# A change to a kernel

A Trainium2 kernel in Tile for eight cores. Each change is traced through the code before it is run; then its result is given, and at the end why.

## The inputs

From the reference program:

~~~python
D_MODEL = 1024
BATCH = 1
SEQ = 512
DEPTH = 2
N_MIXERS = 2
N_Q_HEADS = 8
N_KV_HEADS = 2
HEAD_DIM = D_MODEL // N_Q_HEADS
Q_PER_KV = N_Q_HEADS // N_KV_HEADS
ROT_DIM = HEAD_DIM // 4
ROPE_THETA = 500000.0
WINDOW = 128
BLOCK = 128
D_RNN = 3 * D_MODEL // 2
N_RNN_BLOCKS = 16
RNN_BLOCK_W = D_RNN // N_RNN_BLOCKS
CONV_W = 4
CONV_LEFT = 2
LRU_C = 8.0
D_FF = 4 * D_MODEL
DN_ALPHA = (2.0 * DEPTH) ** 0.25
DN_BETA = (8.0 * DEPTH) ** -0.25
LN_EPS = 1e-5
ADA_INIT = 0.5
N_ATTN_LAYERS = (DEPTH + N_MIXERS - 1) // N_MIXERS
N_RNN_LAYERS = DEPTH // N_MIXERS
kernel_name = "hybrid_swa_rglru_adaln_deepnorm_encoder"
_drawn_inputs = setup_float32
def setup_float32(seed: int = 0) -> dict:
    key = jax.random.key(0)
    ks = jax.random.split(key, 24)
    nrm = lambda k, shape, s: jax.random.normal(k, shape, jnp.float32) * s
    u = jax.random.uniform(ks[17], (N_RNN_LAYERS, 2, D_RNN), jnp.float32, 0.9, 0.999)
    s_lam = u ** (1.0 / LRU_C)
    lam = jnp.log(s_lam) - jnp.log1p(-s_lam)
    return {
        "x": nrm(ks[0], (BATCH, SEQ, D_MODEL), 1.0),
        "c": nrm(ks[1], (BATCH, D_MODEL), 1.0),
        "ada_w": nrm(ks[2], (DEPTH, 2, D_MODEL, 3 * D_MODEL), ADA_INIT * D_MODEL ** -0.5),
        "ada_b": nrm(ks[3], (DEPTH, 2, 3 * D_MODEL), 0.01),
        "ln_g": 1.0 + nrm(ks[4], (DEPTH, 2, D_MODEL), 0.02),
        "ln_b": nrm(ks[5], (DEPTH, 2, D_MODEL), 0.02),
        "attn_w_in": nrm(ks[6], (N_ATTN_LAYERS, D_MODEL, (N_Q_HEADS + 2 * N_KV_HEADS) * HEAD_DIM), D_MODEL ** -0.5),
        "attn_w_out": nrm(ks[7], (N_ATTN_LAYERS, N_Q_HEADS * HEAD_DIM, D_MODEL), DN_BETA * (N_Q_HEADS * HEAD_DIM) ** -0.5),
        "attn_sinks": nrm(ks[8], (N_ATTN_LAYERS, N_Q_HEADS), 1.0),
        "rnn_w_in": nrm(ks[9], (N_RNN_LAYERS, D_MODEL, 2 * D_RNN), D_MODEL ** -0.5),
        "rnn_conv_w": nrm(ks[10], (N_RNN_LAYERS, CONV_W, D_RNN), CONV_W ** -0.5),
        "rnn_conv_b": nrm(ks[11], (N_RNN_LAYERS, D_RNN), 0.01),
        "rnn_w_a": nrm(ks[12], (N_RNN_LAYERS, 2, N_RNN_BLOCKS, RNN_BLOCK_W, RNN_BLOCK_W), RNN_BLOCK_W ** -0.5),
        "rnn_b_a": nrm(ks[13], (N_RNN_LAYERS, 2, D_RNN), 0.01),
        "rnn_w_x": nrm(ks[14], (N_RNN_LAYERS, 2, N_RNN_BLOCKS, RNN_BLOCK_W, RNN_BLOCK_W), RNN_BLOCK_W ** -0.5),
        "rnn_b_x": nrm(ks[15], (N_RNN_LAYERS, 2, D_RNN), 0.01),
        "rnn_lam": lam,
        "rnn_w_out": nrm(ks[16], (N_RNN_LAYERS, D_RNN, D_MODEL), DN_BETA * D_RNN ** -0.5),
        "mlp_w1": nrm(ks[18], (DEPTH, D_MODEL, D_FF), D_MODEL ** -0.5),
        "mlp_w2": nrm(ks[19], (DEPTH, D_FF, D_MODEL), DN_BETA * D_FF ** -0.5),
    }
def setup_float32(seed=0):
    import zlib
    import numpy as np
    out = dict(_drawn_inputs(seed))
    spreads = {}
    factors = {'attn_sinks': 8.0, 'rnn_conv_b': 3.113, 'rnn_b_a': 64.0, 'rnn_b_x': 30.086}
    for name, (base, spread) in spreads.items():
        noise = np.random.default_rng([zlib.crc32(name.encode()), seed]).standard_normal(out[name].shape)
        drawn = base * np.exp(spread * noise) if base else spread * noise
        out[name] = __import__('jax').numpy.asarray(drawn.astype(out[name].dtype))
    for name, factor in factors.items():
        out[name] = (out[name] * factor).astype(out[name].dtype)
    return out
def setup_inputs():
    return {k: jnp.asarray(v).astype(jnp.bfloat16) for k, v in setup_float32(0).items()}
~~~

## The kernel

This version passes the check below. Parts that the changes do not touch are left out, as marked.

~~~python
import numpy as np
import ml_dtypes
import concourse.bass as bass
from concourse import mybir
BF = mybir.dt.bfloat16
F32 = mybir.dt.float32
AF = mybir.ActivationFunctionType
OP = mybir.AluOpType
AX = ("core_a", "core_b", "hbm")
GROUPS = [list(range(8))]
ALPHA = 4.0 ** 0.25
EPS = 1e-5
NEG = -1e30
# ... lines 14 to 30 left out
    mask = np.full((8, 128, 384), NEG, np.float32)
    cs = np.zeros((8, 32, 896), np.float32)
# ... lines 33 to 47 left out
    const = np.zeros((128, 160), np.float32)
# ... lines 49 to 54 left out
def kernel(tc, ins, outs):
# ... lines 56 to 60 left out
    V, S, P, T = nc.vector, nc.scalar, nc.gpsimd, nc.tensor
    with tc.sbuf_pool(name="w", bufs=1) as wp, tc.sbuf_pool(name="a", bufs=1) as ap, \
            tc.psum_pool(name="ps", bufs=8) as pp:
        def ps(dt=F32, n=512):
            return pp.tile([128, n], dt, name="ps", tag="ps")
        M0 = ap.tile([128, 8, 3], F32, name="M0")
        M1 = ap.tile([128, 8, 3], F32, name="M1")
        M2 = ap.tile([128, 8, 6], F32, name="M2")
        hx = [[ap.tile([128, 8, 8, 32], BF, name=f"hx{i}{x}") for x in range(2)] for i in range(2)]
        ad = [[ap.tile([128, 8, 4, 32], BF, name=f"ad{x}{q}") for q in range(2)] for x in range(2)]
        yall = [ap.tile([96, 8, 64], BF, name=f"yall{b}") for b in range(2)]
        MX = [[ap.tile([65, 8, 32], BF, name=f"MX{s}{x}") for x in range(2)] for s in range(3)]
# ... lines 73 to 77 left out
        def exchange(dst, src, acq=None, **kw):
            recv = sems.pop(0)
            inc = cc.remote_dma_broadcast_einops(dst, src, remote_sem=recv, **kw)
            t = cc.last_trigger
            cc.wait_inc(recv, inc, acquire=[dst if acq is None else acq])
            return t
        def gate(d, after):
            tc.add_manual_dep(d.ins, after.ins.name, DEP, reason="pace")
        pid = nc.sync.partition_id()
        va = ap.tile([20, 128], BF, name="va")
        vl = ap.tile([64, 128], BF, name="vl")
        vt2 = ap.tile([12, 96], BF, name="vt2")
        const = ap.tile([128, 160], BF, name="const")
        ident = const[:, 0:128]
        perm = const[0:32, 128:160]
        aw = wp.tile([128, 4, 8, 384], BF, name="aw", tag="aw")
        aw_src = ins["ada_w"].rearrange("l h (k p) n -> (l h) p k n", p=128)
        xw = ap.tile([128, 3, 1024], BF, name="xw", tag="ti8")
        xo = ap.tile([64, 1024], BF, name="xo", tag="zg0")
        x2 = ins["x"].rearrange("b s d -> (b s) d")
        win_off = nc.s_assert_within(pid >> 2, 0, 1) * 128
        cs = ap.tile([32, 896], BF, name="cs", tag="zg1")
        mask = ap.tile([128, 384], BF, name="mask")
        wkv = wp.tile([128, 8, 512], BF, name="wkv")
        wq = wp.tile([128, 8, 1024], BF, name="wq", tag="wq")
        wo = wp.tile([128, 8, 1024], BF, name="wo", tag="wo")
        win_src = ins["attn_w_in"].rearrange("l (k p) n -> p (l k) n", p=128)
        wo_src = ins["attn_w_out"].rearrange("l (k p) n -> p (l k) n", p=128)
        w1 = [wp.tile([128, 8, 512], BF, name="w1a")]
        w2 = [wp.tile([128, 4, 1024], BF, name="w2a")]
        w1_src = ins["mlp_w1"].rearrange("l (k p) n -> l p k n", p=128)
        w2_src = ins["mlp_w2"].rearrange("l (k p) n -> l p k n", p=128)
        ri = wp.tile([128, 8, 2, 192], BF, name="ri")
        ri_src = ins["rnn_w_in"].rearrange("l (k p) (g n) -> p (l k) g n", p=128, g=2)
        wa = wp.tile([97, 2, 2, 2, 96], BF, name="wa")
        ro_src = ins["rnn_w_out"].rearrange("l (k p) n -> p (l k) n", p=96)
        dcw = ap.tile([97, 8, 96], BF, name="dcw")
        sk8 = ap.tile([128, 8], BF, name="sk8")
        nc.sync.dma_start(out=aw[:, 0], in_=aw_src[0])
        nc.scalar.dma_start(out=va[0:8, :], in_=ins["c"].rearrange("b (k p) -> (b k) p", p=128))
        nc.scalar.dma_start(out=const[:], in_=const_d[:])
# ... lines 119 to 137 stand in the diff
        V.memset(ones[:], 1.0 / 1024)
# ... lines 139 to 160 stand in the diff
        V.tensor_copy(vec[:], pv[:, 0:20])
        th = ap.tile([128, 8], F32, name="th")
        S.activation(th[:], vec[:, 0:8], AF.Tanh, scale=0.5)
        hc = ap.tile([128, 8], F32, name="hc")
        V.tensor_scalar(hc[:], vec[:, 0:8], 0.5, None, op0=OP.mult)
        sc = ap.tile([128, 8], BF, name="sc")
        V.scalar_tensor_tensor(sc[:], th[:], 1.0, hc[:], op0=OP.add, op1=OP.mult)
        def ada_gemv(i, dst):
            pt = ps()
            for j in range(3):
                for k in range(8):
                    T.matmul(pt[:, j:j + 1], aw[:, i, k, j * 128:(j + 1) * 128], sc[:, k:k + 1],
                             start=(k == 0), stop=(k == 7))
            V.tensor_tensor(dst, pt[:, 0:3], vec[:, 8 + 3 * i:11 + 3 * i], op=OP.add)
        m0s = ap.tile([128, 3], F32, name="m0s")
# ... lines 176 to 181 stand in the diff
            for c2 in range(2):
                c = cp * 2 + c2
                for i in range(3):
                    T.transpose(px[:, c2 * 512 + i * 128:c2 * 512 + (i + 1) * 128],
                                xw[:, i, c * 128:(c + 1) * 128], ident)
            pxs.append(px)
        pxo = ps(BF, 1024)
        for c in range(8):
            T.transpose(pxo[:, c * 64:(c + 1) * 64], xo[:, c * 128:(c + 1) * 128], const[0:64, 0:64])
        Ms = [ap.tile([128, 24], F32, name=f"M{s}c") for s in range(4)]
        P1 = [ap.tile([128, 24], F32, name=f"P1{s}") for s in range(4)]
        Av = [ap.tile([128, 8], F32, name=f"A{s}") for s in range(4)]
        Bv = [ap.tile([128, 8], F32, name=f"B{s}") for s in range(4)]
        GA = [ap.tile([128, 8], F32, name=f"GA{s}") for s in range(4)]
        V.tensor_copy(Ms[0][:], M0[:].rearrange("p r j -> p (r j)"))
        V.tensor_scalar(P1[0][:], Ms[0][:], 1.0, None, op0=OP.add)
        hT = ap.tile([128, 8, 384], BF, name="hT", tag="aa8")
# ... lines 199 to 206 left out
        for c in range(8):
            sca, shf = P1[0][:, 8 + c:9 + c], Ms[0][:, c:c + 1]
            V.tensor_scalar(ho[:, c, :], pxo[:, c * 64:(c + 1) * 64], sca, shf, op0=OP.mult, op1=OP.add)
        ax = [ap.tile([128, 8, 32], F32, name=f"ax{x}") for x in range(2)]
        for x in range(2):
            S.activation(ax[x][:], pxo[:, 0:512].rearrange("p (c t) -> p c t", c=8)[:, :, 32 * x:32 * x + 32], AF.Copy, scale=ALPHA)
        kT = ap.tile([128, 2, 384], BF, name="kT", tag="gl0")
        for g in range(2):
            pk = ps()
# ... lines 216 to 235 stand in the diff
                T.matmul(pq[:, h * 64:(h + 1) * 64], wq[:, k, h * 128:(h + 1) * 128], ho[:, k, :],
                         start=(k == 0), stop=(k == 7))
        qT = ap.tile([128, 8, 64], BF, name="qT", tag="hs1")
        qf = qT[:].rearrange("p h t -> p (h t)")
        S.activation(qf, pq[:], AF.Copy, scale=128.0 ** -0.5)
        pr = ps()
        T.matmul(pr[0:32, :], perm, qf[0:32, :], start=True, stop=True)
        t1 = ap.tile([32, 8, 64], F32, name="rq1", tag="rt", bufs=2)
# ... lines 244 to 252 stand in the diff
        mx = ap.tile([128, 4], F32, name="mx")
        nm = ap.tile([128, 4], F32, name="nm")
        sm = ap.tile([128, 4], F32, name="sm")
        es = ap.tile([128, 4], F32, name="es")
# ... lines 257 to 295 stand in the diff
        V.tensor_copy(lnv[:], pvl[:, 0:64])
        gs = lambda s: lnv[:, 8 * s:8 + 8 * s]
        bs = lambda s: lnv[:, 32 + 8 * s:40 + 8 * s]
        ag = ap.tile([128, 32], F32, name="ag")
        ab = ap.tile([128, 32], F32, name="ab")
# ... lines 301 to 310 left out
        def bc(a):
            return a.unsqueeze(2).to_broadcast([128, 8, 32])
        def bt(a):
            return a.unsqueeze(1).to_broadcast([128, 8, 32])
        def t32(name, bufs=2):
            return ap.tile([128, 8, 32], F32, name=name, tag="f2", bufs=3)
        axA = [ap.tile([128, 8, 32], F32, name=f"axA{x}") for x in range(2)]
        AR = [ap.tile([128, 8, 32], F32, name=f"AR{x}") for x in range(2)]
        R2 = [ap.tile([128, 32], F32, name=f"R2{x}") for x in range(2)]
        def half(a, x):
            return a.rearrange("p (c h t) -> p c h t", c=8, h=2)[:, :, x, :]
        def send(s, x, p3, mul, add):
            t = t32("hvt")
            V.tensor_tensor(t[:], p3, mul, op=OP.mult)
            hv = ap.tile([128, 8, 32], BF, name="hv", bufs=2)
            V.tensor_tensor(hv[:], t[:], add, op=OP.add)
            dst = hx[s % 2][x]
            return exchange(dst[:].rearrange("p r c t -> p r (c t)"), hv[:].rearrange("p c t -> p (c t)"),
                            repeat="R p f -> S p R f")
        def ln_v(x, p3, mul, add):
            t = t32("vt")
            V.tensor_tensor(t[:], p3, mul, op=OP.mult)
            v = ap.tile([128, 8, 32], BF, name="v", bufs=2)
            V.tensor_tensor(v[:], t[:], add, op=OP.add)
            sq = ap.tile([128, 8, 32], BF, name="sq", bufs=2)
            S.activation(sq[:], v[:], AF.Square)
            return v, sq
        def ln_stat(v, sq):
            pst = ps()
            for c in range(8):
                T.matmul(pst[:, 0:32], ones[:], v[:, c, :], start=(c == 0), stop=(c == 7))
            for c in range(8):
                T.matmul(pst[:, 32:64], ones[:], sq[:, c, :], start=(c == 0), stop=(c == 7))
            return pst
        def ln_var(x, pst):
            m2 = ap.tile([128, 32], F32, name="m2", bufs=2)
            S.activation(m2[:], pst[:, 0:32], AF.Square)
            ve = ap.tile([128, 32], F32, name="ve", bufs=2)
            V.tensor_tensor(ve[:], pst[:, 32:64], m2[:], op=OP.subtract)
            V.tensor_scalar(ve[:], ve[:], 0.0, EPS, op0=OP.max, op1=OP.add)
            V.reciprocal(R2[x][:], ve[:])
            rs = ap.tile([128, 32], F32, name="rs", bufs=2)
            return ve, rs
        def ln_post(s, x, v, pst):
            ve, rs = ln_var(x, pst)
            ms = msr[s][x]
            S.activation(ms[0:1, :], pst[0:1, 0:32], AF.Copy)
            S.activation(ms[32:33, :], ve[32:33, :], AF.Sqrt)
# ... lines 359 to 370 stand in the diff
        def make_bw(i, rhs, n, name):
# ... lines 372 to 380 stand in the diff
        def w1_k(l, x, m):
            if m == 0:
                gT[x] = ap.tile([128, 4, 256], BF, name=f"gT{x}")
            pg = ps()
            for k in range(8):
                mm = T.matmul(pg[:, 0:256], w1[l][:, k, m * 128:(m + 1) * 128], hx[0][x][:, :, k, :], start=(k == 0), stop=False)
            return pg
        def w1_b(l, x, m, pg):
            mm = T.matmul(pg[:, 0:256], BW[l][:, m * 128:(m + 1) * 128], MX[2 * l][x][:].rearrange("p r t -> p (r t)"),
                          start=False, stop=True)
            rl = ap.tile([128, 256], BF, name="rl", bufs=2)
            S.activation(rl[:], pg[:, 0:256], AF.Relu)
            V.tensor_tensor(gT[x][:, m, :], rl[:], rl[:], op=OP.mult)
            return mm
        def w1_pair(l, x, m):
            a = w1_k(l, x, m)
# ... lines 397 to 402 stand in the diff
            py = ps()
            for m in range(4):
                mm = T.matmul(py[:, 0:256], w2[l][:, m, c * 128:(c + 1) * 128], gT[x][:, m, :], start=(m == 0), stop=(m == 3))
            g1 = P1[2 * l + 1][:, 16 + c:17 + c]
            pyv = py[:, 0:256].rearrange("p (s t) -> p s t", s=8)
            dst = asr[x, c // 4][:, :, c % 4, :]
            if c % 2 == 0:
                S.activation(dst, pyv, AF.Copy, scale=g1)
            else:
                V.tensor_scalar(dst, pyv, g1, None, op0=OP.mult)
            if c % 4 == 3:
                q = c // 4
                exchange(ad[x][q][:].rearrange("p r c t -> p r (c t)"), asr[x, q][:].rearrange("p r c t -> p r (c t)"),
                         rearrange="R p S f -> S p R f")
            return mm
        def rs_sum(x):
            py = ps()
            for q in range(2):
                for r in range(8):
# ... lines 422 to 459 stand in the diff
            mm = w2_c(0, 0, c)
        for g in range(2):
# ... lines 462 to 472 stand in the diff
        set_ab(1, 2)
# ... lines 474 to 497 stand in the diff
        send(1, 0, p3, AR[0][:], axA[0][:])
        v, sq = ln_v(0, p3, bt(R2[0][:]), ax[0][:])
        for c in range(2, 5):
            w2_c(0, 1, c)
        pst = ln_stat(v, sq)
        ln_post(1, 0, v, pst)
        for c in range(5, 8):
            w2_c(0, 1, c)
        ros = [wp.tile([96, 8, 1024], BF, name=f"ro{j}", tag=["wq", "wo"][j]) for j in range(2)]
# ... lines 507 to 514 left out
        def rnn_k(x, g, b):
            pz = ps()
            for k in range(8):
                T.matmul(pz[0:96, 0:256], ri[:, k, g, b * 96:(b + 1) * 96], hx[1][x][:, :, k, :], start=(k == 0), stop=False)
            return pz
        def rnn_b(x, g, b, pz):
            T.matmul(pz[0:96, 0:256], BW[2][:, g * 192 + b * 96:g * 192 + (b + 1) * 96], MX[1][x][:].rearrange("p r t -> p (r t)"),
                     start=False, stop=True)
# ... lines 523 to 529 stand in the diff
        p3 = rs_sum(1)
        trig = send(1, 1, p3, AR[1][:], axA[1][:])
        v, sq = ln_v(1, p3, bt(R2[1][:]), ax[1][:])
        rnn_b(0, 1, 0, rnn_k(0, 1, 0))
        pst = ln_stat(v, sq)
        ln_post(1, 1, v, pst)
        rnn_b(0, 1, 1, rnn_k(0, 1, 1))
        set_ab(0, 3)
        for j in range(2):
            gate(nc.sync.dma_start(out=ros[j][:], in_=ro_src[:, 8 * j:8 * j + 8, :]), trig)
        w12 = wp.tile([128, 8192], BF, name="w12", tag="aw")
        w1.append(w12[:, 0:4096].rearrange("p (k n) -> p k n", k=8))
# ... lines 542 to 549 stand in the diff
        def conv(b):
            pc = ps()
            for j in range(4):
                T.matmul(pc[0:96, :], dcw[:, j * 2 + b, :], zps[b][:, j:j + 512], start=(j == 0), stop=(j == 3))
            S.activation(xrs[b][0:96, :], pc[0:96, :], AF.Copy)
        def gates(b, d):
            pr = ps()
            T.matmul(pr[0:96, :], wa[:, 0, d, b, :], xrs[b][:], start=True, stop=True)
# ... lines 558 to 576 left out
        for b in range(2):
            for d in range(2):
# ... lines 579 to 588 left out
                V.scalar_tensor_tensor(ti, ti, 1.0, xrs[b][0:96, :], op0=OP.add, op1=OP.mult)
                V.scalar_tensor_tensor(ti, a, 1.0, ti, op0=OP.add, op1=OP.mult)
                tt[b, d] = (a, ti, tz)
            z = zg[b]
            z2 = ap.tile([96, 512], F32, name="z2", tag="rt", bufs=2)
            P.tensor_tensor(z2[:], z[:], z[:], op=OP.mult)
            P.tensor_scalar(z2[:], z2[:], 0.044715 * 0.7978845608028654, 0.7978845608028654, op0=OP.mult, op1=OP.add)
            P.tensor_tensor(z2[:], z2[:], z[:], op=OP.mult)
# ... lines 597 to 603 stand in the diff
                a, ti, tz = tt[b, d]
                S.activation(tz, tz, AF.Sqrt, scale=0.25)
                (V if d == 0 else P).tensor_tensor(ti, ti, tz, op=OP.mult)
                h = ap.tile([96, 512], BF, name="hs", tag=f"hs{2 * b + d}")
                if d == 0:
                    V.tensor_tensor_scan(h[:], a, ti, 0.0, op0=OP.mult, op1=OP.add)
                else:
                    V.tensor_tensor_scan(h[:, ::-1], a[:, ::-1], ti[:, ::-1], 0.0, op0=OP.mult, op1=OP.add)
                hs.append(h)
            V.tensor_tensor(hs[0][:], hs[0][:], hs[1][:], op=OP.add)
            yT = ap.tile([96, 512], BF, name=f"yT{b}", tag=["Pb", "vv"][b])
            V.tensor_tensor(yT[:], hs[0][:], gl[b][:], op=OP.mult)
            exchange(yall[b][:], yT[:].rearrange("p (s t) -> p s t", s=8), rearrange="R p S f -> S p R f")
            py = ps()
            for c in range(8):
                for r in range(8):
# ... lines 620 to 633 stand in the diff
        for x in range(2):
            send(2, x, p3s[x], bc(GA[2][:]), axA[x][:])
        for x in range(2):
            vs[x] = ln_v(x, p3s[x], bc(P1[2][:, 16:24]), ax[x][:])
# ... lines 638 to 679 stand in the diff
~~~

## The check

Each version is built for the chip and then run in the instruction-level simulator with its race detector on. The run must end, and the outputs must be finite and agree with the reference within bounds. A version can fail by a data race, a semaphore race, a deadlock, NaN or inf, wrong values, a read of memory that it has not written, or a refusal by the build. The simulator fills memory that was never written with NaN and refuses most reads of bytes that still belong to an earlier tile. Tile gives a tile its slot at its first write; tiles of one tag take their slots in the order in which the code first writes them, while other ready work may be reordered; a deadlock over slots is found when the kernel is built.

## Change 1, to the kernel above

~~~diff
--- before.py
+++ after.py
@@ -119,19 +119,27 @@
         nc.scalar.dma_start(out=va[8:20, :], in_=ins["ada_b"].rearrange("l h (k p) -> (l h k) p", p=128))
         nc.sync.dma_start(out=xw[:], in_=x2[bass.ds(win_off, 384), :].rearrange("(i p) d -> p i d", p=128))
         nc.sync.dma_start(out=xo[:], in_=x2[bass.ds(pid * 64, 64), :])
-        nc.sync.dma_start(out=wkv[:], in_=win_src[:, :, 1024:1536])
-        nc.scalar.dma_start(out=sk8[:], in_=ins["attn_sinks"][0:1, :].to_broadcast([128, 8]))
+        nc.sync.dma_start(out=wkv[:, :, 0:256], in_=win_src[:, :, 1024:1280])
+        P.dma_start(out=vt2[0:8, :], in_=ins["rnn_conv_w"].rearrange("l j (b p) -> (l j b) p", p=96))
+        P.dma_start(out=vt2[8:12, :], in_=ins["rnn_lam"].rearrange("l d (b p) -> (l d b) p", p=96))
+        P.dma_start(out=sk8[:], in_=ins["attn_sinks"][0:1, :].to_broadcast([128, 8]))
+        V.memset(dcw[96:97, :, :], 0.0)
         def load_rest(after):
             ds = [nc.sync.dma_start(out=cs[:], in_=cs_d[bass.ds(pid, 1), :, :].rearrange("o p f -> (o p) f"))]
             for j in range(2):
                 ds.append(nc.sync.dma_start(out=wq[:, :, j * 512:(j + 1) * 512], in_=win_src[:, :, j * 512:(j + 1) * 512]))
             ds.append(nc.sync.dma_start(out=mask[:], in_=mask_d[bass.ds(pid, 1), :, :].rearrange("o p f -> (o p) f")))
-            for j in range(2):
-                ds.append(nc.sync.dma_start(out=wo[:, :, j * 512:(j + 1) * 512], in_=wo_src[:, :, j * 512:(j + 1) * 512]))
-            ds.append(nc.sync.dma_start(out=vl[0:32, :], in_=ins["ln_g"].rearrange("l h (k p) -> (l h k) p", p=128)))
-            ds.append(nc.sync.dma_start(out=vl[32:64, :], in_=ins["ln_b"].rearrange("l h (k p) -> (l h k) p", p=128)))
+            ds.append(nc.sync.dma_start(out=wkv[:, :, 256:512], in_=win_src[:, :, 1280:1536]))
             ds.append(nc.sync.dma_start(out=aw[:, 1], in_=aw_src[1]))
+            ds.append(nc.sync.dma_start(out=wo[:, :, 0:512], in_=wo_src[:, :, 0:512]))
+            for d in ds:
+                gate(d, after)
+        def load_rest2(after):
+            ds = [nc.sync.dma_start(out=wo[:, :, 512:1024], in_=wo_src[:, :, 512:1024])]
             ds.append(nc.sync.dma_start(out=w1[0][:], in_=w1_src[0]))
+            ds.append(nc.sync.dma_start(out=dcw[96:97, 0:2, :], in_=ins["rnn_conv_b"].rearrange("l (b p) -> l b p", p=96)))
+            ds.append(nc.sync.dma_start(out=wa[96:97, 0], in_=ins["rnn_b_a"].rearrange("l d (b p) -> l d b p", p=96)))
+            ds.append(nc.sync.dma_start(out=wa[96:97, 1], in_=ins["rnn_b_x"].rearrange("l d (b p) -> l d b p", p=96)))
             for d in ds:
                 gate(d, after)
         ones = ap.tile([128, 128], BF, name="ones")
@@ -139,22 +147,17 @@
         msr = [[ap.tile([65, 32], BF, name=f"ms{s}{x}") for x in range(2)] for s in range(3)]
         for p in msr:
             for t in p:
-                P.memset(t[:], 0.0)
+                V.memset(t[:], 0.0)
         AB = [ap.tile([128, 8, 65], BF, name=f"AB{i}") for i in range(2)]
         sel = ap.tile([65, 96], BF, name="sel")
         for t in AB:
-            P.memset(t[:], 0.0)
-        P.memset(sel[:], 0.0)
-        P.memset(sel[64:65, :], 1.0)
-        P.memset(dcw[96:97, :, :], 0.0)
+            V.memset(t[:], 0.0)
+        V.memset(sel[:], 0.0)
+        V.memset(sel[64:65, :], 1.0)
         zps = [ap.tile([97, 516], BF, name=f"zp{b}") for b in range(2)]
-        for b in range(2):
-            P.memset(zps[b][:, 0:2], 0.0)
-            P.memset(zps[b][:, 514:516], 0.0)
-            P.memset(zps[b][96:97, :], 1.0)
         xrs = [ap.tile([97, 512], BF, name=f"xr{b}") for b in range(2)]
-        for b in range(2):
-            P.memset(xrs[b][96:97, :], 1.0)
+        dum = ap.tile([1, 1], F32, name="dum")
+        V.memset(dum[:], 0.0)
         pv = ps(BF, 1024)
         T.transpose(pv[:, 0:20], va[:], const[0:20, 0:20])
         vec = ap.tile([128, 20], F32, name="vec")
@@ -176,6 +179,25 @@
         ada_gemv(0, m0s[:])
         trig = exchange(M0[:], m0s[:], repeat="R p f -> S p R f")
         load_rest(trig)
+        P.dma_start(out=vl[0:32, :], in_=ins["ln_g"].rearrange("l h (k p) -> (l h k) p", p=128))
+        P.dma_start(out=vl[32:64, :], in_=ins["ln_b"].rearrange("l h (k p) -> (l h k) p", p=128))
+        pv2 = ps(BF, 1024)
+        T.transpose(pv2[0:96, 0:12], vt2[:], const[0:12, 0:12])
+        vr = ap.tile([96, 12], F32, name="vr")
+        V.tensor_copy(vr[:], pv2[0:96, 0:12])
+        sp = ap.tile([96, 4], F32, name="sp")
+        spa = ap.tile([96, 4], F32, name="spa")
+        lamr = vr[:, 8:12]
+        S.activation(spa[:], lamr, AF.Abs)
+        S.activation(spa[:], spa[:], AF.Exp, scale=-1.0)
+        S.activation(spa[:], spa[:], AF.Ln, bias=1.0)
+        S.activation(dum[:], dum[:], AF.Exp)
+        V.tensor_scalar(sp[:], lamr, -1.0, 0.0, op0=OP.mult, op1=OP.max)
+        V.tensor_tensor(sp[:], sp[:], spa[:], op=OP.add)
+        sp2 = ap.tile([96, 4], F32, name="sp2")
+        nsp4 = ap.tile([96, 4], F32, name="nsp4")
+        V.tensor_scalar(sp2[:], sp[:], 2.0, None, op0=OP.mult)
+        V.tensor_scalar(nsp4[:], sp[:], -4.0, None, op0=OP.mult)
         pxs = []
         for cp in range(4):
             px = ps(BF, 1024)
@@ -216,20 +238,16 @@
             for k in range(8):
                 T.matmul(pk[:, 0:384], wkv[:, k, g * 128:(g + 1) * 128], hT[:, k, :], start=(k == 0), stop=(k == 7))
             S.activation(kT[:, g, :], pk[:, 0:384], AF.Copy)
-        vv = ap.tile([128, 3, 256], BF, name="vv", tag="vv")
-        for i in range(3):
-            pk = ps()
-            for k in range(8):
-                T.matmul(pk[:, 0:256], hT[:, k, i * 128:(i + 1) * 128], wkv[:, k, 256:512], start=(k == 0), stop=(k == 7))
-            S.activation(vv[:, i, :], pk[:, 0:256], AF.Copy)
         for g in range(2):
             pr = ps()
             T.matmul(pr[0:32, 0:384], perm, kT[0:32, g, :], start=True, stop=True)
             t1 = ap.tile([32, 384], F32, name="rk1", tag="rt", bufs=2)
             t2 = ap.tile([32, 384], F32, name="rk2", tag="rt", bufs=2)
+            V.tensor_tensor(t2[:], kT[0:32, g, :], cs[:, 0:384], op=OP.mult)
             V.tensor_tensor(t1[:], pr[0:32, 0:384], cs[:, 384:768], op=OP.mult)
-            V.tensor_tensor(t2[:], kT[0:32, g, :], cs[:, 0:384], op=OP.mult)
             V.tensor_tensor(kT[0:32, g, :], t1[:], t2[:], op=OP.add)
+        for i in range(8):
+            V.tensor_scalar(dcw[0:96, i, :], const[0:96, 0:96], vr[:, i:i + 1], None, op0=OP.mult)
         pq = ps()
         for h in range(8):
             for k in range(8):
@@ -244,9 +262,11 @@
         t2 = ap.tile([32, 8, 64], F32, name="rq2", tag="rt", bufs=2)
         cq = cs[:, 768:832].unsqueeze(1).to_broadcast([32, 8, 64])
         sq_ = cs[:, 832:896].unsqueeze(1).to_broadcast([32, 8, 64])
+        V.tensor_tensor(t2[:], qT[0:32, :, :], cq, op=OP.mult)
         V.tensor_tensor(t1[:], pr[0:32, :].rearrange("p (h t) -> p h t", h=8), sq_, op=OP.mult)
-        V.tensor_tensor(t2[:], qT[0:32, :, :], cq, op=OP.mult)
-        V.tensor_tensor(qT[0:32, :, :], t1[:], t2[:], op=OP.add)
+        for g in range(2):
+            V.tensor_tensor(qT[0:32, 4 * g:4 * g + 4, :], t1[:, 4 * g:4 * g + 4], t2[:, 4 * g:4 * g + 4], op=OP.add)
+        vv = ap.tile([128, 3, 256], BF, name="vv", tag="vv")
         sk = ap.tile([128, 4], F32, name="sk")
         V.tensor_copy(sk[0:64, :], sk8[0:64, 0::2])
         V.tensor_copy(sk[64:128, :], sk8[64:128, 1::2])
@@ -257,39 +277,58 @@
         rc = ap.tile([128, 4], F32, name="rc")
         Pb = ap.tile([128, 4, 384], BF, name="Pb", tag="Pb")
         dg = ap.tile([128, 4, 128], BF, name="dg", tag="hs0")
+        PT = ap.tile([128, 3, 512], BF, name="PT", tag="tz8")
+        oT = ap.tile([128, 8, 64], BF, name="oT", tag="hs2")
+        scs = []
         for j in range(4):
             s_ = ps()
             T.matmul(s_[:, 0:384], ident, mask[:], start=True, stop=False)
             T.matmul(s_[:, 0:384], qf[:, j * 128:(j + 1) * 128], kT[:, j // 2, :], start=False, stop=True)
-            V.reduce_max(mx[:, j:j + 1], s_[:, 0:384], axis=mybir.AxisListType.X)
-            V.tensor_scalar(nm[:, j:j + 1], mx[:, j:j + 1], sk[:, j:j + 1], -1.0, op0=OP.max, op1=OP.mult)
-            S.activation(Pb[:, j, :], s_[:, 0:384], AF.Exp, bias=nm[:, j:j + 1], accum_out=sm[:, j:j + 1])
-            S.activation(es[:, j:j + 1], sk[:, j:j + 1], AF.Exp, bias=nm[:, j:j + 1])
-            V.tensor_tensor(rc[:, j:j + 1], sm[:, j:j + 1], es[:, j:j + 1], op=OP.add)
-            V.reciprocal(rc[:, j:j + 1], rc[:, j:j + 1])
-            V.tensor_scalar(dg[:, j, :], ident, rc[:, j:j + 1], None, op0=OP.mult)
-        PT = ap.tile([128, 3, 512], BF, name="PT", tag="tz8")
-        pts = [ps() for _ in range(3)]
-        for j in range(4):
+            scs.append(s_)
+        for i in range(3):
+            pk = ps()
+            for k in range(8):
+                T.matmul(pk[:, 0:256], hT[:, k, i * 128:(i + 1) * 128], wkv[:, k, 256:512], start=(k == 0), stop=(k == 7))
+            S.activation(vv[:, i, :], pk[:, 0:256], AF.Copy)
+        for g in range(2):
+            for j in (2 * g, 2 * g + 1):
+                V.reduce_max(mx[:, j:j + 1], scs[j][:, 0:384], axis=mybir.AxisListType.X)
+                V.tensor_scalar(nm[:, j:j + 1], mx[:, j:j + 1], sk[:, j:j + 1], -1.0, op0=OP.max, op1=OP.mult)
+                S.activation(Pb[:, j, :], scs[j][:, 0:384], AF.Exp, bias=nm[:, j:j + 1], accum_out=sm[:, j:j + 1])
+            a, b = 2 * g, 2 * g + 2
+            V.tensor_tensor(es[:, a:b], sk[:, a:b], nm[:, a:b], op=OP.add)
+            S.activation(es[:, a:b], es[:, a:b], AF.Exp)
+            V.tensor_tensor(rc[:, a:b], sm[:, a:b], es[:, a:b], op=OP.add)
+            V.reciprocal(rc[:, a:b], rc[:, a:b])
+            for j in (a, a + 1):
+                V.tensor_scalar(dg[:, j, :], ident, rc[:, j:j + 1], None, op0=OP.mult)
+        S.activation(dum[:], dum[:], AF.Sqrt)
+        m1s = ap.tile([128, 3], F32, name="m1s")
+        ada_gemv(1, m1s[:])
+        trig = exchange(M1[:], m1s[:], repeat="R p f -> S p R f")
+        load_rest2(trig)
+        pyg = []
+        for g in range(2):
+            pts = [ps() for _ in range(3)]
             for i in range(3):
-                T.matmul(pts[i][:, j * 128:(j + 1) * 128], Pb[:, j, i * 128:(i + 1) * 128], dg[:, j, :], start=True, stop=True)
-        for i in range(3):
-            if i == 1:
-                S.activation(PT[:, i, :], pts[i][:], AF.Copy)
-            else:
-                V.tensor_copy(PT[:, i, :], pts[i][:])
-        po = ps()
-        for g in range(2):
+                for j in (2 * g, 2 * g + 1):
+                    T.matmul(pts[i][:, (j % 2) * 128:(j % 2) * 128 + 128], Pb[:, j, i * 128:(i + 1) * 128], dg[:, j, :], start=True, stop=True)
             for i in range(3):
-                T.matmul(po[:, g * 256:(g + 1) * 256], vv[:, i, g * 128:(g + 1) * 128], PT[:, i, g * 256:(g + 1) * 256],
+                if i == 1:
+                    S.activation(PT[:, i, g * 256:(g + 1) * 256], pts[i][:, 0:256], AF.Copy)
+                else:
+                    V.tensor_copy(PT[:, i, g * 256:(g + 1) * 256], pts[i][:, 0:256])
+            po = ps()
+            for i in range(3):
+                T.matmul(po[:, 0:256], vv[:, i, g * 128:(g + 1) * 128], PT[:, i, g * 256:(g + 1) * 256],
                          start=(i == 0), stop=(i == 2))
-        oT = ap.tile([128, 8, 64], BF, name="oT", tag="hs2")
-        S.activation(oT[:].rearrange("p h t -> p (h t)"), po[:], AF.Copy)
-        py = ps()
-        for c in range(8):
-            for k in range(8):
-                T.matmul(py[:, c * 64:(c + 1) * 64], wo[:, k, c * 128:(c + 1) * 128], oT[:, k, :],
-                         start=(k == 0), stop=(k == 7))
+            S.activation(oT[:, 4 * g:4 * g + 4, :].rearrange("p h t -> p (h t)"), po[:, 0:256], AF.Copy)
+            py = ps()
+            for c in range(8):
+                for k in range(4):
+                    T.matmul(py[:, c * 64:(c + 1) * 64], wo[:, 4 * g + k, c * 128:(c + 1) * 128], oT[:, 4 * g + k, :],
+                             start=(k == 0), stop=(k == 3))
+            pyg.append(py)
         pvl = ps(BF, 1024)
         T.transpose(pvl[:, 0:64], vl[:], const[0:64, 0:64])
         lnv = ap.tile([128, 64], F32, name="lnv")
@@ -359,12 +398,19 @@
             S.activation(rs[:], R2[x][:], AF.Sqrt)
             if s == 1:
                 V.tensor_copy(ms[64:65, :], rs[64:65, :])
-            exchange(MX[s][x][:].rearrange("p r t -> p r t"), ms[:], repeat="R p f -> S p R f")
+            trig = exchange(MX[s][x][:].rearrange("p r t -> p r t"), ms[:], repeat="R p f -> S p R f")
             xc = t32("xc")
             V.tensor_tensor(xc[:], v[:], bt(pst[:, 0:32]), op=OP.subtract)
             V.tensor_tensor(xc[:], xc[:], bt(rs[:]), op=OP.mult)
             V.tensor_tensor(xc[:], xc[:], bc(ag[:, 8 * s:8 * s + 8]), op=OP.mult)
             V.tensor_tensor(ax[x][:], xc[:], bc(ab[:, 8 * s:8 * s + 8]), op=OP.add)
+            if s == 2:
+                V.tensor_tensor(axv[x][:], ax[x][:], bt(ve[:]), op=OP.mult)
+                V.tensor_tensor(epv[x][:], ve[0:1, :], ve[0:1, :], op=OP.mult)
+                V.tensor_scalar(epv[x][:], epv[x][:], EPS, None, op0=OP.mult)
+            return trig
+        axv = [ap.tile([128, 8, 32], BF, name=f"axv{x}") for x in range(2)]
+        epv = [ap.tile([1, 32], F32, name=f"epv{x}") for x in range(2)]
         def set_ab(i, s):
             V.tensor_scalar(AB[i][:, :, 0:1], Av[s][:].unsqueeze(2), -1.0, None, op0=OP.mult)
             V.tensor_copy(AB[i][:, :, 32:33], Bv[s][:].unsqueeze(2))
@@ -372,9 +418,20 @@
             pb = ps()
             for k in range(8):
                 T.matmul(pb[0:65, 0:n], AB[i][:, k, :], rhs(k), start=(k == 0), stop=(k == 7))
+                if k in (2, 5):
+                    yield None
             bw = ap.tile([65, n], BF, name=name, tag="bw2" if n == 384 else "bw0")
             S.activation(bw[:], pb[0:65, 0:n], AF.Copy)
-            return bw
+            yield None
+            yield bw
+        def pre_add(s, x, p3, axt, first):
+            t = t32("pa")
+            V.tensor_tensor(t[:], p3, bc(GA[s][:]), op=OP.mult)
+            V.tensor_tensor(axA[x][:], axt[:], bc(Av[s + 1][:]), op=OP.mult) if first else None
+            V.tensor_tensor(axA[x][:], axA[x][:], t[:], op=OP.add)
+            t = t32("pb")
+            V.tensor_tensor(t[:], p3, bc(P1[s][:, 16:24]), op=OP.mult)
+            V.tensor_tensor(ax[x][:], axt[:], t[:], op=OP.add)
         gT = {}
         asr = {}
         BW = {}
@@ -397,6 +454,13 @@
             b = w1_k(l, x, m + 1)
             w1_b(l, x, m, a)
             return w1_b(l, x, m + 1, b)
+        def w1_quad(l, x):
+            a = [w1_k(l, x, m) for m in range(3)]
+            w1_b(l, x, 0, a[0])
+            w1_b(l, x, 1, a[1])
+            a.append(w1_k(l, x, 3))
+            w1_b(l, x, 2, a[2])
+            w1_b(l, x, 3, a[3])
         def w2_c(l, x, c):
             if c % 4 == 0:
                 asr[x, c // 4] = ap.tile([128, 8, 4, 32], BF, name=f"as{x}{c // 4}")
@@ -422,38 +486,32 @@
                     T.matmul(py[:, q * 128:(q + 1) * 128], ident, ad[x][q][:, r].rearrange("p c t -> p (c t)"),
                              start=(r == 0), stop=(r == 7))
             return py[:, 0:256].rearrange("p (c t) -> p c t", c=8)
-        m1s = ap.tile([128, 3], F32, name="m1s")
-        ada_gemv(1, m1s[:])
-        exchange(M1[:], m1s[:], repeat="R p f -> S p R f")
         mods(1, M1[:])
         set_ab(0, 1)
         for x in range(2):
-            V.tensor_tensor(axA[x][:], ax[x][:], bc(Av[1][:]), op=OP.mult)
+            pre_add(0, x, half(pyg[0][:, 0:512], x), ax[x], True)
         sched = tc.manual_schedule(engines={ET.PE, ET.Pool})
         sched.__enter__()
-        p3s = [half(py[:, 0:512], x) for x in range(2)]
+        p3s = [half(pyg[1][:, 0:512], x) for x in range(2)]
         vs = {}
-        for x in range(2):
-            trig = send(0, x, p3s[x], bc(GA[0][:]), axA[x][:])
-        dw2 = nc.sync.dma_start(out=w2[0][:], in_=w2_src[0])
+        trig = send(0, 0, p3s[0], bc(GA[0][:]), axA[0][:])
+        dw2 = nc.sync.dma_start(out=w2[0][:, :, 0:512], in_=w2_src[0][:, :, 0:512])
         gate(dw2, trig)
+        trig = send(0, 1, p3s[1], bc(GA[0][:]), axA[1][:])
         for x in range(2):
             vs[x] = ln_v(x, p3s[x], bc(P1[0][:, 16:24]), ax[x][:])
-        BW[0] = make_bw(0, lambda k: w1[0][:, k, :], 512, "bw0")
+        bwg = make_bw(0, lambda k: w1[0][:, k, :], 512, "bw0")
+        next(bwg)
         pst = ln_stat(*vs[0])
-        ln_post(0, 0, vs[0][0], pst)
+        tr0 = ln_post(0, 0, vs[0][0], pst)
+        next(bwg)
         pst = ln_stat(*vs[1])
         ln_post(0, 1, vs[1][0], pst)
-        small = []
-        small.append(nc.scalar.dma_start(out=vt2[0:8, :], in_=ins["rnn_conv_w"].rearrange("l j (b p) -> (l j b) p", p=96)))
-        small.append(nc.scalar.dma_start(out=vt2[8:12, :], in_=ins["rnn_lam"].rearrange("l d (b p) -> (l d b) p", p=96)))
-        small.append(nc.scalar.dma_start(out=dcw[96:97, 0:2, :], in_=ins["rnn_conv_b"].rearrange("l (b p) -> l b p", p=96)))
-        small.append(nc.scalar.dma_start(out=wa[96:97, 0], in_=ins["rnn_b_a"].rearrange("l d (b p) -> l d b p", p=96)))
-        small.append(nc.scalar.dma_start(out=wa[96:97, 1], in_=ins["rnn_b_x"].rearrange("l d (b p) -> l d b p", p=96)))
-        for d in small:
-            gate(d, trig)
-        w1_pair(0, 0, 0)
-        mm = w1_pair(0, 0, 2)
+        next(bwg)
+        BW[0] = next(bwg)
+        dw2 = nc.sync.dma_start(out=w2[0][:, :, 512:1024], in_=w2_src[0][:, :, 512:1024])
+        gate(dw2, tr0)
+        w1_quad(0, 0)
         for i in (2, 3):
             gate(nc.sync.dma_start(out=aw[:, i], in_=aw_src[i]), dw2)
         for c in range(8):
@@ -462,11 +520,16 @@
             gate(nc.sync.dma_start(out=ri[:, :, g, :], in_=ri_src[:, :, g, bass.ds(pid * 192, 192)]), mm)
         gate(nc.sync.dma_start(out=wa[0:96, 0], in_=ins["rnn_w_a"].rearrange("l d n i j -> i (l d) n j")), mm)
         gate(nc.sync.dma_start(out=wa[0:96, 1], in_=ins["rnn_w_x"].rearrange("l d n i j -> i (l d) n j")), mm)
-        w1_pair(0, 1, 0)
+        for b in range(2):
+            V.memset(zps[b][:, 0:2], 0.0)
+            V.memset(zps[b][:, 514:516], 0.0)
+            V.memset(zps[b][96:97, :], 1.0)
+            V.memset(xrs[b][96:97, :], 1.0)
         m2s = ap.tile([128, 6], F32, name="m2s")
         for i in range(2):
             ada_gemv(i + 2, m2s[:, 3 * i:3 * i + 3])
         exchange(M2[:], m2s[:], repeat="R p f -> S p R f")
+        w1_pair(0, 1, 0)
         w1_pair(0, 1, 2)
         mods(2, M2[:, :, 0:3])
         mods(3, M2[:, :, 3:6])
@@ -474,24 +537,6 @@
         for x in range(2):
             V.tensor_tensor(axA[x][:], ax[x][:], bc(Av[2][:]), op=OP.mult)
             V.tensor_tensor(AR[x][:], bt(R2[x][:]), bc(Av[2][:]), op=OP.mult)
-        pv2 = ps(BF, 1024)
-        T.transpose(pv2[0:96, 0:12], vt2[:], const[0:12, 0:12])
-        vr = ap.tile([96, 12], F32, name="vr")
-        V.tensor_copy(vr[:], pv2[0:96, 0:12])
-        sp = ap.tile([96, 4], F32, name="sp")
-        spa = ap.tile([96, 4], F32, name="spa")
-        lamr = vr[:, 8:12]
-        S.activation(spa[:], lamr, AF.Abs)
-        S.activation(spa[:], spa[:], AF.Exp, scale=-1.0)
-        S.activation(spa[:], spa[:], AF.Ln, bias=1.0)
-        V.tensor_scalar(sp[:], lamr, -1.0, 0.0, op0=OP.mult, op1=OP.max)
-        V.tensor_tensor(sp[:], sp[:], spa[:], op=OP.add)
-        sp2 = ap.tile([96, 4], F32, name="sp2")
-        nsp4 = ap.tile([96, 4], F32, name="nsp4")
-        V.tensor_scalar(sp2[:], sp[:], 2.0, None, op0=OP.mult)
-        V.tensor_scalar(nsp4[:], sp[:], -4.0, None, op0=OP.mult)
-        for i in range(8):
-            P.tensor_scalar(dcw[0:96, i, :], const[0:96, 0:96], vr[:, i:i + 1], None, op0=OP.mult)
         for c in range(2):
             w2_c(0, 1, c)
         p3 = rs_sum(0)
@@ -523,7 +568,7 @@
             dst = th_view(zps[b][0:96, 2:514] if g == 0 else zg[b][:], x)
             V.tensor_tensor(dst, pz[0:96, 0:256].rearrange("p (r t) -> p r t", r=8),
                             RSB[x][:].rearrange("p (r t) -> p r t", r=8), op=OP.mult)
-        BW[2] = make_bw(1, lambda k: ri[:, k].rearrange("p g n -> p (g n)"), 384, "bw2")
+        *_, BW[2] = make_bw(1, lambda k: ri[:, k].rearrange("p g n -> p (g n)"), 384, "bw2")
         make_rsb(0)
         for g, b in ((0, 0), (0, 1)):
             rnn_b(0, g, b, rnn_k(0, g, b))
@@ -542,8 +587,10 @@
         w2.append(w12[:, 4096:8192].rearrange("p (k n) -> p k n", k=4))
         gate(nc.sync.dma_start(out=w1[1], in_=w1_src[1]), trig)
         gate(nc.sync.dma_start(out=w2[1], in_=w2_src[1]), trig)
-        pzs = [rnn_k(1, 0, 0), rnn_k(1, 0, 1)]
+        S.activation(dum[:], dum[:], AF.Tanh)
+        pzs = [rnn_k(1, 0, 0)]
         make_rsb(1)
+        pzs.append(rnn_k(1, 0, 1))
         rnn_b(1, 0, 0, pzs[0])
         rnn_b(1, 0, 1, pzs[1])
         pri = {}
@@ -597,7 +644,7 @@
             S.activation(z2[:], z2[:], AF.Tanh)
             P.tensor_scalar(z2[:], z2[:], 0.5, 0.5, op0=OP.mult, op1=OP.add)
             P.tensor_tensor(gl[b][:], z2[:], z[:], op=OP.mult)
-        pyb = []
+        *_, BW[1] = make_bw(0, lambda k: w1[1][:, k, :], 512, "bw1")
         for b in range(2):
             hs = []
             for d in range(2):
@@ -620,14 +667,8 @@
                     T.matmul(py[:, c * 64:(c + 1) * 64], ros[r // 4][:, (2 * r + b) % 8, c * 128:(c + 1) * 128],
                              yall[b][:, r, :], start=(r == 0), stop=(r == 7))
             if b == 0:
-                BW[1] = make_bw(0, lambda k: w1[1][:, k, :], 512, "bw1")
                 for x in range(2):
-                    t = t32("pa")
-                    V.tensor_tensor(t[:], half(py[:, 0:512], x), bc(GA[2][:]), op=OP.mult)
-                    V.tensor_tensor(axA[x][:], axA[x][:], t[:], op=OP.add)
-                    t = t32("pb")
-                    V.tensor_tensor(t[:], half(py[:, 0:512], x), bc(P1[2][:, 16:24]), op=OP.mult)
-                    V.tensor_tensor(ax[x][:], ax[x][:], t[:], op=OP.add)
+                    pre_add(2, x, half(py[:, 0:512], x), ax[x], False)
         sched = tc.manual_schedule(engines={ET.PE, ET.Pool})
         sched.__enter__()
         p3s = [half(py[:, 0:512], x) for x in range(2)]
@@ -638,42 +679,67 @@
         for x in range(2):
             pst = ln_stat(*vs[x])
             ln_post(2, x, vs[x][0], pst)
-        def finish(x, v, pst):
-            xc = t32("xc")
-            V.tensor_tensor(xc[:], v[:], bt(pst[:, 0:32]), op=OP.subtract)
-            ve, rs = ln_var(x, pst)
-            S.activation(rs[:], R2[x][:], AF.Sqrt)
-            V.tensor_tensor(xc[:], xc[:], bt(rs[:]), op=OP.mult)
-            V.tensor_tensor(xc[:], xc[:], bc(gs(3)), op=OP.mult)
-            of = ap.tile([128, 8, 32], BF, name="of", bufs=2)
-            V.tensor_tensor(of[:], xc[:], bc(bs(3)), op=OP.add)
+        Gt = ap.tile([128, 2, 256], F32, name="Gt", tag="tz8")
+        gsrc = [ins["ln_g"], ins["ln_b"]]
+        Gb = ap.tile([128, 2, 256], BF, name="Gb", tag="aa8")
+        for u in range(2):
+            for j in range(4):
+                nc.sync.dma_start(out=Gb[32 * j:32 * j + 32, u, :],
+                                  in_=gsrc[u][1, 1:2, 256 * j:256 * j + 256].to_broadcast([32, 256]))
+        V.tensor_copy(Gt[:], Gb[:])
+        onef = ap.tile([1, 1], F32, name="onef")
+        V.memset(onef[:], 1.0)
+        epp = ap.tile([128, 2], F32, name="epp")
+        pep = ps()
+        for x in range(2):
+            T.matmul(pep[:, x:x + 1], epv[x][:].unsqueeze(1).to_broadcast([1, 4, 32]), onef[:], start=True, stop=True)
+        V.tensor_copy(epp[:], pep[:, 0:2])
+        def fin_sum(x):
+            py = ps()
+            for q in range(2):
+                T.matmul(py[:, q * 128:(q + 1) * 128], ident, axv[x][:, 4 * q:4 * q + 4, :].rearrange("p c t -> p (c t)"), start=True, stop=False)
+                for r in range(8):
+                    T.matmul(py[:, q * 128:(q + 1) * 128], ident, ad[x][q][:, r].rearrange("p c t -> p (c t)"),
+                             start=False, stop=(r == 7))
+            v = ap.tile([128, 8, 32], BF, name="v", bufs=2)
+            V.tensor_copy(v[:].rearrange("p c t -> p (c t)"), py[:, 0:256])
+            sq = ap.tile([128, 8, 32], BF, name="sq", bufs=2)
+            S.activation(sq[:].rearrange("p c t -> p (c t)"), py[:, 0:256], AF.Square)
+            return v, sq
+        def finish(x, v, sq):
+            pst = ps()
+            for c in range(8):
+                T.matmul(pst[:, 0:1], v[:, c, :].unsqueeze(1).to_broadcast([128, 4, 32]), ones[:, 0:1], start=(c == 0), stop=(c == 7))
+            for c in range(8):
+                T.matmul(pst[:, 1:2], sq[:, c, :].unsqueeze(1).to_broadcast([128, 4, 32]), ones[:, 0:1], start=(c == 0), stop=(c == 7))
             pf = ps(BF, 1024)
             for c in range(8):
                 j = c // 2
-                T.transpose(pf[32 * j:32 * j + 32, (c % 2) * 128:(c % 2) * 128 + 128], of[:, c, :], ident, tile_position=(0, 32 * j))
+                T.transpose(pf[32 * j:32 * j + 32, (c % 2) * 128:(c % 2) * 128 + 128], v[:, c, :], ident, tile_position=(0, 32 * j))
+            st = ap.tile([128, 4], F32, name="st", bufs=2)
+            V.tensor_copy(st[:, 0:2], pst[:, 0:2])
+            V.tensor_tensor(st[:, 2:3], st[:, 0:1], st[:, 0:1], op=OP.mult)
+            V.tensor_tensor(st[:, 2:3], st[:, 1:2], st[:, 2:3], op=OP.subtract)
+            V.scalar_tensor_tensor(st[:, 2:3], st[:, 2:3], 0.0, epp[:, x:x + 1], op0=OP.max, op1=OP.add)
+            S.activation(st[:, 3:4], st[:, 2:3], AF.Sqrt)
+            V.reciprocal(st[:, 3:4], st[:, 3:4])
+            xc = ap.tile([128, 256], F32, name="xcT", tag="f2", bufs=3)
+            V.scalar_tensor_tensor(xc[:], pf[:, 0:256], st[:, 0:1], Gt[:, 0], op0=OP.subtract, op1=OP.mult)
             ot = ap.tile([128, 256], BF, name="ot", bufs=2)
-            V.tensor_copy(ot[:], pf[:, 0:256])
+            V.scalar_tensor_tensor(ot[:], xc[:], st[:, 3:4], Gt[:, 1], op0=OP.mult, op1=OP.add)
             exchange(oall[x], ot[:], repeat="R p f -> S p R f")
             for j in range(4):
                 nc.sync.dma_start(out=outs[0].rearrange("b (r h t) (j f) -> (b h) j t r f", h=2, t=32, j=4)[x, j],
                                   in_=oall[x][32 * j:32 * j + 32, :, :])
-        w1_pair(1, 0, 0)
-        w1_pair(1, 0, 2)
+        w1_quad(1, 0)
         for c in range(8):
             w2_c(1, 0, c)
         w1_pair(1, 1, 0)
         w1_pair(1, 1, 2)
-        p3 = rs_sum(0)
-        v, sq = ln_v(0, p3, bt(R2[0][:]), ax[0][:])
-        for c in range(2):
+        v, sq = fin_sum(0)
+        for c in range(8):
             w2_c(1, 1, c)
-        pst = ln_stat(v, sq)
-        for c in range(2, 5):
-            w2_c(1, 1, c)
-        finish(0, v, pst)
-        for c in range(5, 8):
-            w2_c(1, 1, c)
-        v, sq = ln_v(1, rs_sum(1), bt(R2[1][:]), ax[1][:])
-        finish(1, v, ln_stat(v, sq))
+        finish(0, v, sq)
+        finish(1, *fin_sum(1))
         sched.__exit__(None, None, None)
         ccx.__exit__(None, None, None)
~~~

### Trace

1. Hunks in order.
 - Loads: `wkv` comes in two halves; `vt2`, `sk8`, `vl` move to the Pool queue; `load_rest` splits in two.
 - Memsets go from Pool to Vector; `dum` is new.
 - The `rnn_lam`/`vr`/`dcw` work moves up. V projections move after the scores. Rotary products swap order.
 - Attention runs in two halves g, giving `pyg[0]`, `pyg[1]`. The M1 exchange moves up.
 - `ln_post` gains `axv`, `epv` and a return value. `make_bw` becomes a generator; `pre_add` and `w1_quad` are new.
 - `w2[0]` loads in halves. zps/xrs memsets and the M2 exchange move. `bw1` is built earlier.
 - The final normalization uses `Gb` (tag aa8), `Gt` (tag tz8), `epp`, `fin_sum` and a new `finish`.

2. Are all bytes of the split loads written before use? `wkv[:, :, 0:256]` takes source columns 1024:1280 and `wkv[:, :, 256:512]` takes 1280:1536, covering 512. K uses columns g*128, up to 256; V uses 256:512. `wo` halves 0:512 and 512:1024 cover 1024, `w2[0]` likewise. `dcw[96:97]` is zeroed by Vector, then columns 0:2 are loaded; the overlap is tracked in that order. Every old destination in `load_rest` and `small` still has one writer.

3. Do the gates close a cycle? `wo[:, :, 512:1024]` waits for the M1 trigger, which needs `m1s`, which needs `aw[:, 1]`, gated only on the M0 trigger. No attention output feeds `ada_gemv(1)`. The second `w2[0]` half waits for `tr0`, which needs the first residual sums and `ln_stat`. `aw[:, 2]` and `aw[:, 3]` wait for that load, and `ada_gemv(2)` follows on PE. The first `w2_c(0, 0, c)` needs no M2 data, so the chain runs one way.

4. Early `vr`: `T.transpose(pv2[0:96, 0:12], vt2[:], ...)` follows both `vt2` DMAs. `V.tensor_scalar(dcw[0:96, i, :], ...)` reads `vr` afterwards, with the same operands as the old Pool form, and rows 0:96 are disjoint from row 96. `zps` borders and ones rows are written before `rnn_b` fills 2:514, and `xrs` row 96 before `gates`.

5. Tag rt has two slots. The first writes are now t2, t1, t2, t1 for K, then t2, t1 for Q. Each pair is released by its sum, and both members fit together, so the swap cannot starve itself. `kT` is overwritten only by the sum, after `pr` and t2 have read it.

6. PSUM slots, eight. Scores take four, the V projections three, `ada_gemv(1)` one. The next, `pts[0]`, needs a slot back: the `pk` banks are freed by Scalar copies and `scs[0]` by `reduce_max` and Exp, none of which needs `pts`. Per half: three `pts`, one `po`, one `py`; only the two `pyg` stay, plus `pvl` briefly. `pyg[0]` is read by `pre_add`, which waits for M1, already sent. No closed loop appears.

7. Attention indices. g=0: j=0,1 go to columns 0 and 128, copied to `PT[:, i, 0:256]`; g=1: j=2,3 to the same columns of new banks, copied to 256:512. `po[:, 0:256]` goes to `oT` heads 4g..4g+3. The projection multiplies `wo[:, 4 * g + k]` by `oT[:, 4 * g + k]`, k=0..3, so the two sums together cover eight heads. Groups open one after another in a bank, so a later clear of has_written finds the earlier group complete. `es` is exp(sk+nm), as before.

8. `pre_add(0, ...)`: `axA` takes `axt*Av[1]` before `ax` is overwritten, then adds `pyg[0]*GA[0]`; `ax` adds `pyg[0]*P1`. `send` and `ln_v` add the same products of `pyg[1]`. The sum is complete. For s=2 `first` is False and `axA` was filled earlier.

9. Does the generator stop in the right place? The three `next` calls end after k=2, after k=5, and after the copy; the fourth yields `bw`. `*_, BW[2] = ...` takes the last value. `bw1` reuses tag bw0 after every `w1_b(0, ...)` and after `set_ab(0, 3)`; its weights wait for an earlier send.

10. `w1_quad` holds three banks, frees two through Relu, then takes a fourth. With two `pst`, `pb` and `pep` draining independently, eight suffice. `gT[x]` is made at m=0.

11. Final algebra. Formerly v = p3/ve + ax. Now `fin_sum` adds `axv = ax*ve` to p3, giving ve·v. The variance scales by ve², and `epv` is ve²·EPS, so the normalized value is unchanged. `pep` spreads epv[t] over partitions 32j+t, one of four repeats.

12. Layout and operands: transpose j=c//2 puts token t at partition 32j+t, column (c%2)*128+p, feature 128c+p = 256j+f. `Gb` rows 32j..32j+31 hold `256 * j : 256 * j + 256` of layer 1, half 1, matching the old index 3. `axv` is BF like `ident`; `epv` and `onef` are both F32. `pf` is the only PSUM tensor input of its `scalar_tensor_tensor`, within the Trainium skill's PSUM page limit of one. `pst` sums with 1/1024 give mean and mean square. The stationary operand `unsqueeze(1).to_broadcast([128, 4, 32])` has 128 columns in 2-D free form, partitions from dim 0; the Trainium skill states no ban on a zero step there, and the builder's own check is not printed.

13. Reused tags: `Gt` needs 2048 bytes against `PT`'s 3072; `Gb` 1024 against `hT`'s 6144. Their predecessors end no later than the scans, before these first writes. `xcT` is 1024 bytes, as other f2 tiles. `axv` and `epv` add about 1.3 KB, while `of` (two of 512 bytes) goes.

14. Exchanges: the count is unchanged (M1 moved, none added), each pops its own semaphore, and all cores run the same order. `ad[1]` for the last sum is awaited by its own exchange before `fin_sum(1)`.

15. Weighing: no printed line leaves a read unwritten, a cycle or a changed value. The riskiest access is the zero-step stationary operand in `finish`; its 128 columns match `pst[:, 0:1]` and the token layout of `pf`. The forecast is a pass, the builder's view of that operand being the main doubt.

Verdict before the run: it passes the check (chance of passing: 76 in 100).

### Result

The version was refused by the build.

~~~text
AssertionError: matmul: the stationary operand (lhsT) lowers to [[32, 1], [0, 4], [1, 32]], which must be a [K, M] pattern with exactly one free dimension (got 3 dims including the partition dim); slice or rearrange lhsT so its free dims merge (the compiler back end: "RHS AP can only have one free dimension")
~~~

## Trying a fix

The builder allows a stationary operand one free dimension. The refused pattern [[32, 1], [0, 4], [1, 32]] is `epv[x][:].unsqueeze(1).to_broadcast([1, 4, 32])`: one partition with row step 32, then four repeats at step 0, then 32 tokens. Steps 0 and 1 cannot merge into one run of 128. Step 12 counted 128 columns and accepted this form. Change 1's `pep` matmul set off the message, and both `pst` matmuls in `finish` repeat the slip with `v[:, c, :]` and `sq[:, c, :]`. This repair supplies 128 stored columns holding four token copies. The copies can be made where `epv`, `v` and `sq` are written, so the statistics keep their partition layout. `v` and `sq` then need 2048 bytes each, the size of the finished `rt` tiles such as `z2`.

~~~diff
--- before.py
+++ after.py
@@ -407,9 +407,10 @@
             if s == 2:
                 V.tensor_tensor(axv[x][:], ax[x][:], bt(ve[:]), op=OP.mult)
-                V.tensor_tensor(epv[x][:], ve[0:1, :], ve[0:1, :], op=OP.mult)
+                ve4 = ve[0:1, :].unsqueeze(1).to_broadcast([1, 4, 32])
+                V.tensor_tensor(epv[x][:], ve4, ve4, op=OP.mult)
                 V.tensor_scalar(epv[x][:], epv[x][:], EPS, None, op0=OP.mult)
             return trig
         axv = [ap.tile([128, 8, 32], BF, name=f"axv{x}") for x in range(2)]
-        epv = [ap.tile([1, 32], F32, name=f"epv{x}") for x in range(2)]
+        epv = [ap.tile([1, 4, 32], F32, name=f"epv{x}") for x in range(2)]
         def set_ab(i, s):
             V.tensor_scalar(AB[i][:, :, 0:1], Av[s][:].unsqueeze(2), -1.0, None, op0=OP.mult)
@@ -693,5 +694,5 @@
         pep = ps()
         for x in range(2):
-            T.matmul(pep[:, x:x + 1], epv[x][:].unsqueeze(1).to_broadcast([1, 4, 32]), onef[:], start=True, stop=True)
+            T.matmul(pep[:, x:x + 1], epv[x][:].rearrange("p j t -> p (j t)"), onef[:], start=True, stop=True)
         V.tensor_copy(epp[:], pep[:, 0:2])
         def fin_sum(x):
@@ -702,19 +703,20 @@
                     T.matmul(py[:, q * 128:(q + 1) * 128], ident, ad[x][q][:, r].rearrange("p c t -> p (c t)"),
                              start=False, stop=(r == 7))
-            v = ap.tile([128, 8, 32], BF, name="v", bufs=2)
-            V.tensor_copy(v[:].rearrange("p c t -> p (c t)"), py[:, 0:256])
-            sq = ap.tile([128, 8, 32], BF, name="sq", bufs=2)
-            S.activation(sq[:].rearrange("p c t -> p (c t)"), py[:, 0:256], AF.Square)
+            py4 = py[:, 0:256].rearrange("p (c t) -> p c t", c=8).unsqueeze(2).to_broadcast([128, 8, 4, 32])
+            v = ap.tile([128, 8, 128], BF, name="v4", tag="rt", bufs=2)
+            V.tensor_copy(v[:].rearrange("p c (j t) -> p c j t", j=4), py4)
+            sq = ap.tile([128, 8, 128], BF, name="sq4", tag="rt", bufs=2)
+            S.activation(sq[:].rearrange("p c (j t) -> p c j t", j=4), py4, AF.Square)
             return v, sq
         def finish(x, v, sq):
             pst = ps()
             for c in range(8):
-                T.matmul(pst[:, 0:1], v[:, c, :].unsqueeze(1).to_broadcast([128, 4, 32]), ones[:, 0:1], start=(c == 0), stop=(c == 7))
+                T.matmul(pst[:, 0:1], v[:, c, :], ones[:, 0:1], start=(c == 0), stop=(c == 7))
             for c in range(8):
-                T.matmul(pst[:, 1:2], sq[:, c, :].unsqueeze(1).to_broadcast([128, 4, 32]), ones[:, 0:1], start=(c == 0), stop=(c == 7))
+                T.matmul(pst[:, 1:2], sq[:, c, :], ones[:, 0:1], start=(c == 0), stop=(c == 7))
             pf = ps(BF, 1024)
             for c in range(8):
                 j = c // 2
-                T.transpose(pf[32 * j:32 * j + 32, (c % 2) * 128:(c % 2) * 128 + 128], v[:, c, :], ident, tile_position=(0, 32 * j))
+                T.transpose(pf[32 * j:32 * j + 32, (c % 2) * 128:(c % 2) * 128 + 128], v[:, c, 0:32], ident, tile_position=(0, 32 * j))
             st = ap.tile([128, 4], F32, name="st", bufs=2)
             V.tensor_copy(st[:, 0:2], pst[:, 0:2])
~~~

All three stationary operands become one run of 128 columns, and the transpose reads the first 32. The `rt` slots do not grow; `epv` adds 768 bytes in all. The second sum's tiles wait for the first `finish`, whose PE work comes earlier in code, so that wait closes no loop. The four-dimensional broadcast copies from PSUM are new. The larger risk is a second fault elsewhere in change 1 that the refusal hid. Chance of passing: 77 in 100.

The patched version was refused by the build.

~~~text
ValueError: Not enough space for pool "a" with 120.78125 kb per partition, max_allocated=0 in MemoryType.SB. There was 120.34375 kb per partition left
Pool allocated at kernel.py:62
~~~

### A second try, on top of the first

The run shows no operand refusal; the first patch fell short on space. Pool `a` needs 120.78125 kb per partition and 120.34375 kb are left, so it is over by 0.4375 kb, 448 bytes. The first patch widened each `epv` from 32 to 128 floats, 128 to 512 bytes. Two of them add 768 bytes, 0.75 kb, which is more than the excess; without them the pool needs 120.03125 kb. `v4` and `sq4` share `rt`, already at 2048 bytes a slot, and add nothing. This repair supplies 128 stored columns without new space. `epv` goes back to 32 floats, and its four copies for both x go into one 1024-byte tile of tag `rt`, written just before `pep`, when the earlier users of `rt` are finished.

~~~diff
--- before.py
+++ after.py
@@ -407,10 +407,9 @@
             if s == 2:
                 V.tensor_tensor(axv[x][:], ax[x][:], bt(ve[:]), op=OP.mult)
-                ve4 = ve[0:1, :].unsqueeze(1).to_broadcast([1, 4, 32])
-                V.tensor_tensor(epv[x][:], ve4, ve4, op=OP.mult)
+                V.tensor_tensor(epv[x][:], ve[0:1, :], ve[0:1, :], op=OP.mult)
                 V.tensor_scalar(epv[x][:], epv[x][:], EPS, None, op0=OP.mult)
             return trig
         axv = [ap.tile([128, 8, 32], BF, name=f"axv{x}") for x in range(2)]
-        epv = [ap.tile([1, 4, 32], F32, name=f"epv{x}") for x in range(2)]
+        epv = [ap.tile([1, 32], F32, name=f"epv{x}") for x in range(2)]
         def set_ab(i, s):
             V.tensor_scalar(AB[i][:, :, 0:1], Av[s][:].unsqueeze(2), -1.0, None, op0=OP.mult)
@@ -692,7 +691,10 @@
         V.memset(onef[:], 1.0)
         epp = ap.tile([128, 2], F32, name="epp")
+        epr = ap.tile([1, 2, 128], F32, name="epr", tag="rt", bufs=2)
+        for x in range(2):
+            V.tensor_copy(epr[:, x, :].rearrange("p (j t) -> p j t", j=4), epv[x][:].unsqueeze(1).to_broadcast([1, 4, 32]))
         pep = ps()
         for x in range(2):
-            T.matmul(pep[:, x:x + 1], epv[x][:].rearrange("p j t -> p (j t)"), onef[:], start=True, stop=True)
+            T.matmul(pep[:, x:x + 1], epr[:, x, :], onef[:], start=True, stop=True)
         V.tensor_copy(epp[:], pep[:, 0:2])
         def fin_sum(x):
~~~

The pool total falls by 0.75 kb to 120.03125 kb, under 120.34375. `epr` holds one `rt` slot until the two `pep` matmuls, which precede `fin_sum(0)` in PE order, so `v4` and `sq4` can follow without a closed loop. Each `epr` slice is one run of 128 columns. The margin is 0.3125 kb. A fault in change 1 that appears only after allocation, in scheduling or the simulator, remains the main risk. Chance of passing: 77 in 100.

The patched version passed the check.

The run confirms that the build accepts the dense operands, that pool `a` fits, and that the outputs pass; the patched version was not run on a chip. The patch cures the fault and keeps the change. With two `rt` slots, `v4` and `sq4` of the second `fin_sum` wait until `finish(0, v, sq)` has read the first pair. That adds no order: only PE reads the first pair, and under the manual schedule PE does so before the matmuls of the second `fin_sum`, whose sums those tiles are written from. No other printed stationary operand needs the same mending.

## Why change 1 failed

The deciding rule is the builder's, given by its message: a stationary operand has one free dimension, so its free dimensions must merge into one. Before the change the statistics used `ones[:]` as the stationary operand and the data as the moving one, so no broadcast stood there.

The second refusal has its own rule: the slots of a pool must fit the space left in each partition, and a tile with a tag of its own adds its full size for each buffer. A tile in an existing tag adds nothing while it is no larger than that tag's slot.

On a chip. The build refuses this version, so no program exists and nothing reaches a chip.

The trace in hindsight. Step 12 went wrong. It saw the shape, "128 columns in 2-D free form, partitions from dim 0", and rested on "the Trainium skill states no ban on a zero step there", while it left the builder's own check open. The zero step was taken as the question; the number of free dimensions was the deciding one, and a ban that was not found closes nothing.

Step 11 passed the operand that was refused first. It noted that "`pep` spreads epv[t] over partitions 32j+t, one of four repeats" and checked only the value. Writing out that operand's pattern would have shown two free dimensions that do not merge.

Step 15 named the `finish` operand as the riskiest access, which shares the rule, but it is not the one that the build met first.

The first try counted its 768 new bytes and named a second fault elsewhere in change 1 as the larger risk. Its own bytes were the trouble: the patched version drops them, and the pool fits.

To carry over. When a change feeds a broadcast or rearranged view to a matmul as lhsT, write its step and count pairs after lowering and check that the free dimensions merge into one. A correct column total does not show this; a materialised dense copy does satisfy it, and its bytes must fit the pool, for instance in a slot whose earlier tiles are finished.
